# A change to a kernel

A Trainium2 kernel in raw Bass. Each change is traced through the code before it is run; then its result is given, and at the end why.

## The inputs

From the reference program:

~~~python
D_MODEL = 1024
BATCH = 1
SEQ = 256
DEPTH = 1
N_HEADS_A = 8
HEAD_DIM = 64
N_KV_GROUPS = 2
Q_PER_GROUP = N_HEADS_A // N_KV_GROUPS
D_ATTN = N_HEADS_A * HEAD_DIM
D_KV = N_KV_GROUPS * HEAD_DIM
CMP_BLOCK = 32
CMP_STRIDE = 16
CMP_HIDDEN = 256
SLC_BLOCK = 64
N_SELECT = 16
N_LOCAL = 2
WINDOW = 512
Q_CHUNK = 128
ATTN_SCALE = HEAD_DIM ** -0.5
NEG = -1e30
FORCE_SCORE = 1e4
D_RNN = D_MODEL
N_RNN_BLOCKS = 16
RNN_BLOCK = D_RNN // N_RNN_BLOCKS
CONV_WIDTH = 4
LRU_C = 8.0
D_FF = 4 * D_MODEL
EPS = 1e-6
IN_SIZES = (D_ATTN, D_KV, D_KV, D_KV, D_KV, D_KV, D_KV, N_HEADS_A * 3, D_RNN, D_RNN, D_MODEL, D_MODEL)
IN_SPLITS = tuple(int(v) for v in np.cumsum(IN_SIZES)[:-1])
D_IN = int(sum(IN_SIZES))
DEPTH_2 = 2
Q_BLOCK = 128
RMS_EPS = 1e-6
NEG_INF = -1e30
A_HEADS = 8
A_LATENT = 256
IDX_HEADS = 8
IDX_DIM = 64
TOPK_MAX = 256
B_HEADS = 4
C_HEADS = 16
REL_BUCKETS = 32
REL_MAX_DIST = 128
REL_HEADS = A_HEADS + B_HEADS
PEER_HEADS = 8
PEER_QDIM = 256
PEER_NKEYS = 128
def setup_inputs(seed=0):
    out = dict(first_inputs(seed))
    for name, value in second_inputs(seed + 1).items():
        if name != "x":
            out[name + "_2"] = value
    return out
def setup_inputs(seed=0):
    import zlib
    import numpy as np
    out = dict(_drawn_inputs(seed))
    spreads = {}
    factors = {'norm1_w': 4.917,
     'cmp_pos_k': 8.0,
     'cmp_pos_v': 2.999,
     'conv_b': 3.28,
     'lru_b_a': 8.0,
     'lru_b_i': 8.0,
     'norm2_w': 2.669,
     'norm_mix_2': 5.18,
     'norm_ffn_2': 4.563,
     'norm_final_2': 2.794,
     'a_kv_norm_2': 8.0,
     'b_lambda_2': 2.811,
     'b_subln_2': 8.0}
    for name, (base, spread) in spreads.items():
        noise = np.random.default_rng([zlib.crc32(name.encode()), seed]).standard_normal(out[name].shape)
        drawn = base * np.exp(spread * noise) if base else spread * noise
        out[name] = __import__('jax').numpy.asarray(drawn.astype(out[name].dtype))
    for name, factor in factors.items():
        out[name] = (out[name] * factor).astype(out[name].dtype)
    return out
~~~

## The kernel

This version passes the check below. Parts that the changes do not touch are left out, as marked.

~~~python
import math
from contextlib import ExitStack
import concourse.bass as bass
from concourse import mybir
F32 = mybir.dt.float32
U32 = mybir.dt.uint32
ACT = mybir.ActivationFunctionType
ALU = mybir.AluOpType
AX = mybir.AxisListType
P = 128
S = 256
NT = S // P
D = 1024
KC = D // P
WRING = 4
ARING = 4
GRING = 16
ROUND = 8
NEG = -1e30
EPS = 1e-6
NCMP = 15
# ... lines 22 to 46 left out
SOURCE = list(range(UNITS))
# ... lines 48 to 62 left out
for _n, _w in [("ident", 128), ("mean", 128), ("mean128", 128), ("ones", 128), ("causal", 256),
               ("cmask", 32), ("cbias", 32), ("iota", 16), ("ind", 16), ("flip", 128), ("buckets", 384)]:
# ... lines 65 to 69 left out
PER = 2 * SLOTS
# ... lines 71 to 82 left out
PLACES = [places(lead) for lead in LEADS]
V_AT = [{i: p for p, (kind, i) in enumerate(made) if kind == "v"} for made in PLACES]
# ... lines 85 to 106 left out
AHEAD = 6
# ... lines 108 to 110 left out
def build(nc, x_dram, c_row, ada, weights, small, vecs, cons, experts_u, experts_v, out):
    ctx = ExitStack()
    with ctx:
# ... lines 114 to 117 left out
        def sem(name):
            return ctx.enter_context(nc.semaphore(name))
# ... lines 120 to 123 left out
        W = sb("W", [P, GRING * D])
# ... lines 125 to 129 left out
        relrow = sb("relrow", [P, 384])
# ... lines 131 to 138 left out
        mx = sb("mx", [P, 2, 8])
        sums = sb("sums", [P, 2, 8])
        facs = sb("facs", [P, 2, 8])
        VT = sb("VT", [P, 4 * 512])
        G = sb("G", [P, NT, 24])
        sel = [Z[:, u * S:(u + 1) * S] for u in (44, 28)]
        work = Z[:, 42 * S:44 * S].rearrange("p (t s) -> p t s", t=2)
        m8 = sb("m8", [P, NT, 8])
        wi = sb("wi", [P, NT, 8])
        tiny = sb("tiny", [P, 64])
        lrow = crow[:, 0:S]
        idx = crow[:, S:S + NT * SLOTS].bitcast(U32)
        dots = crow[:, 2 * S:2 * S + NT * SLOTS]
        gate = crow[:, 3 * S:3 * S + NT * SLOTS]
        psL = ps("psL", [P, 4, 512])
        psS = ps("psS", [P, 2, 512])
        psT = ps("psT", [P, 512])
        psO = ps("psO", [P, 512])
        reld = nc.dram_tensor("rel_rows", [12, 384], F32, kind="Internal").ap()
        def V(name, a=0, b=None):
            b = a + 1 if b is None else b
            return vec[:, VEC[name] + a:VEC[name] + b]
        def C(name, w, parts=P, a=0):
            return con[0:parts, CON[name] + a:CON[name] + a + w]
        def zu(u, n=1, parts=slice(0, P)):
            return Z[parts, u * S:(u + n) * S]
        def chunk(t, k, n=1):
            return t[:, k * S:(k + n) * S]
        def toks(t, u, T, parts=slice(0, P), w=P):
            return t[parts, u * S + T * P:u * S + T * P + w]
        def hid(kv, m):
            a = 1024 + (kv * 2 + m) * 32
            return W[:, a:a + 30]
        bias0, bias1 = bias[:, 0:12 * P], bias[:, 12 * P:]
        aring = W[:, 8 * D:(8 + ARING) * D].rearrange("p (a d) -> p a d", a=ARING)
        h_t = [Z[:, (29 + 4 * T) * S:(33 + 4 * T) * S] for T in range(NT)]
        acc = [Z[:, (37 + 4 * T) * S:(41 + 4 * T) * S] for T in range(NT)]
# ... lines 176 to 180 left out
            if l == 0 and T == 0:
                return Z[:, 33 * S:41 * S], [Z[:, u * S:(u + 1) * S] for u in (41, 42, 43, 20, 21, 22, 23)]
            return bias[:, 0:8 * S], [bias[:, u * S:(u + 1) * S] for u in range(8, 15)]
        def tile_of(t, u, n, T):
            return t[:, u * S:(u + n) * S].rearrange("p (c s) -> p c s", s=S)[:, :, T * P:(T + 1) * P]
        first_place = tiny[:, 16:32]
        cprob, kcT, VTc = W[:, 1280:1536], W[:, 1536:1552], W[:, 1664:1792]
        Wt = [W[:, i * KC * S:(i + 1) * KC * S] for i in (1, 6, 2, 7)]
        ident = C("ident", P)
        diag = [C("flip", P, a=i * P) for i in range(4)] + [relrow[:, i * P:(i + 1) * P] for i in range(3)]
        pacc = psL[:, 2:4, :]
        hps = psL[:, 0:2, :].rearrange("p b n -> p (b n)")
        beside = (psO, psT)
        LATE = ("even1", "odd0", "odd1")
        x_in, vec_in, con_in, small_in = sem("x_in"), sem("vec_in"), sem("con_in"), sem("small_in")
# ... lines 196 to 202 stand in the diff
            sem(n) for n in ("sq_ready", "ss_ready", "rv_ready", "rstd_ready", "n_ready"))
        dve_step, act_step = sem("dve_step"), sem("act_step")
        scores_ready, smax_ready, exp_done, p_ready = (
            sem(n) for n in ("scores_ready", "smax_ready", "exp_done", "p_ready"))
        pt_ready, pt_copied, o_ready, o_copied = (
            sem(n) for n in ("pt_ready", "pt_copied", "o_ready", "o_copied"))
        turned, turn_taken = sem("turned"), sem("turn_taken")
        gates_ready = sem("gates_ready")
        flat_ready, kv2_ready, kv2_taken = (sem(n) for n in ("flat_ready", "kv2_ready", "kv2_taken"))
        hid_turned, hid_ready = sem("hid_turned"), sem("hid_ready")
        cs_ready, csub_ready, cexp_ready, cp_ready, cpt_ready = (
            sem(n) for n in ("cs_ready", "csub_ready", "cexp_ready", "cp_ready", "cpt_ready"))
        xc_ready, lru_act, lru_dve, h_ready = (sem(n) for n in ("xc_ready", "lru_act", "lru_dve", "h_ready"))
        mean_in = sem("mean_in")
        sig_ready, hsq_ready, pair_ready = sem("sig_ready"), sem("hsq_ready"), sem("pair_ready")
        ckv_sq, ckv_ss, ckv_ready = sem("ckv_sq"), sem("ckv_ss"), sem("ckv_ready")
        lam_in, lam_sum, lam_exp = sem("lam_in"), sem("lam_sum"), sem("lam_exp")
        li_ready, li_relu, li_added, sel_ready = (
            sem(n) for n in ("li_ready", "li_relu", "li_added", "sel_ready"))
        od_sq, od_ss, od_rv, od_rstd, od_ready = (
            sem(n) for n in ("od_sq", "od_ss", "od_rv", "od_rstd", "od_ready"))
        f_act, f_ready = sem("f_act"), sem("f_ready")
        key_scores, key_taken, best_in, gexp = (
            sem(n) for n in ("key_scores", "key_taken", "best_in", "gexp"))
        idx_ready = sem("idx_ready")
        row_landed = [sem(f"row_landed{j}") for j in range(GRING)]
        row_dve, row_pe, act_ready, w_ready = (sem(n) for n in ("row_dve", "row_pe", "act_ready", "w_ready"))
        diag_ready, acc_taken = sem("diag_ready"), sem("acc_taken")
        h_held = sem("h_held")
        stored = sem("stored")
# ... lines 233 to 254 left out
        def score(kind, n, m, w):
            return psS[:, m, 0:w] if kind in LATE else (psL if m else psS)[:, n % 2, 0:w]
        def spread(n, j, of):
            return n * (j + 1) // of - n * j // of
        def hid_rows(kv):
            return W[0:2 * NCMP, 12288 + kv * S:12288 + (kv + 1) * S]
        def hid_bank(a):
            return psL[:, a, :] if a < 2 else psS[:, a - 2, :]
        def keys_of(T):
            return P * (T + 1)
        def causal(T):
            return con[:, CON["causal"] + P * (1 - T):CON["causal"] + S]
        def relbias(h, T, n=1):
            return bias0[:, h * P:(h + n) * P] if T == 0 else bias1[:, h * S:(h + n) * S]
        jobs = []
        for T in range(NT):
            for h in range(8):
                j, b = h % 4, h // 4
                rows = slice(64 * b, 64 * b + 64)
                jobs.append(dict(kind="nsa", T=T, rows=[rows, rows], q=[ZQ + j] * 2, k=[ZKS, ZKW],
                                 bias=causal(T), fac=G[:, T, 3 * h + 1:3 * h + 3],
# ... lines 276 to 278 left out
        for T in range(NT):
            for j in range(4):
                jobs.append(dict(kind="dsa", T=T, rows=[slice(0, 64), slice(64, 128)],
# ... lines 282 to 286 left out
            for h in range(4):
                jobs.append(dict(kind="diff", T=T, rows=[slice(0, 64), slice(64, 128)],
# ... lines 289 to 292 left out
        for T in range(NT):
            for j in range(8):
                jobs.append(dict(kind="forget", T=T, rows=[slice(0, 64), slice(64, 128)],
                                 q=[OQ + j] * 2, k=[OK + j] * 2, bias=causal(T), fac=None,
# ... lines 297 to 306 left out
            return KC * (n - (n > 2))
        NORM = {"even0": 4, "even1": 5, "odd0 mix": 6, "odd0": 7, "odd1 mix": 8, "odd1": 9, "final0": 10, "final1": 11}
        TURNS_PEER = {(0, 0): 11, (0, 1): 17, (1, 0): 23, (1, 1): 25}
        block = ctx.enter_context(nc.Block())
        @block.sync
        def _(sp):
            first = CON["ones"]
            sp.dma_start(con[:, 0:first], cons[:, 0:first]).then_inc(mean_in, 16)
            sp.dma_start(vec[:], vecs).then_inc(vec_in, 16)
            sp.dma_start(con[:, first:], cons[:, first:]).then_inc(con_in, 16)
            def unit(j, i):
                g = i * WRING + j
                if not isinstance(g, int) or g >= WRING:
                    sp.wait_ge(unit_done, g - WRING + 1)
                src = weights[SOURCE[g]] if isinstance(g, int) else weights[bass.ds(g, 1)].rearrange("a p n -> (a p) n")
# ... lines 322 to 335 stand in the diff
                    unit(j, i)
            for g in range(moved[0] * WRING, moved[1] * WRING):
                unit(g % WRING, g // WRING)
            with sp.Fori(moved[1], UNITS // WRING) as i:
                for j in range(WRING):
                    unit(j, i)
            for g in range(UNITS // WRING * WRING, UNITS):
                unit(g % WRING, g // WRING)
            def of_tile(t, c, n, T):
                return t[:, c * S:(c + n) * S].rearrange("p (c s) -> p c s", s=S)[:, :, T * P:(T + 1) * P]
            for T, c, n in ((0, 0, 8), (1, 0, 4), (1, 4, 4)):
                sp.wait_ge(n_ready, n_at(NORM[f"final{T}"]) + c + n)
                sp.dma_start(of_tile(out, c, n, T), of_tile(N, c, n, T)).then_inc(stored, 16)
            sp.wait_ge(stored, 48)
        @block.gpsimd
        def _(pool):
            def ada_load(j, i):
                if not isinstance(i, int):
                    pool.wait_ge(ada_used, i * ARING + j - ARING + 1)
                    src = ada[bass.ds(i * ARING + j, 1)].rearrange("a p n -> (a p) n")
                else:
                    src = ada[j]
                pool.dma_start(aring[:, j, :], src).then_inc(ada_landed[j], 16)
# ... lines 359 to 364 left out
            for n in range(4 * PER):
                kind, i = PLACES[n // PER][n % PER]
                t = n // PER
                for part, (head, _) in enumerate(PARTS[t]):
                    if kind == "u" and i == head * TOPK:
# ... lines 370 to 374 left out
                pool.indirect_dma_start(
                    W[:, slot * D:(slot + 1) * D], None, experts_u if kind == "u" else experts_v,
                    bass.IndirectOffsetOnAxis(ap=idx[:, at:at + 1], axis=0)
                ).then_inc(row_landed[slot], 16)
        @block.tensor
        def _(pe):
            def mm(o, l, r, first=True, last=True):
                return pe.matmul(o, l, r, start=first, stop=last)
# ... lines 383 to 386 left out
            def rows(n):
# ... lines 388 to 392 left out
                for p in range(stream["place"], upto):
# ... lines 394 to 402 left out
                    for b in range(2):
                        m = mm(pacc[:, b, :], diag[(count - 1) % len(diag)],
                               W[:, slot * D + b * 512:slot * D + (b + 1) * 512], first, last)
                    m.then_inc(row_pe, 1)
                stream["place"] = max(stream["place"], upto)
            def project(name, rhs, cols=S, chunks=None):
                if OUT0[name]:
                    pe.wait_ge(out_taken, OUT0[name])
                def unit(j, i):
# ... lines 412 to 414 left out
                    for k in range(KC):
                        if chunks is not None and isinstance(i, int) and i == j == 0:
                            pe.wait_ge(n_ready, chunks + k + 1)
                        m = mm(psL[:, j % 4, 0:cols], w[:, k * P:(k + 1) * P], rhs(k), k == 0, k == KC - 1)
                    m.then_inc(unit_done, 1)
                rounds(pe, N_OUT[name], unit, peel=chunks is not None)
            def project_beside(name, rhs, before, after, units=None, chunks=None):
                pe.wait_ge(out_taken, OUT0[name])
                for j in units or range(N_OUT[name]):
# ... lines 424 to 428 left out
                    for k in range(KC):
                        if chunks is not None and j == 0:
                            pe.wait_ge(n_ready, chunks + k + 1)
                        m = mm(beside[j % 2][:, 0:P], w[:, k * P:(k + 1) * P], rhs(k), k == 0, k == KC - 1)
                    m.then_inc(unit_done, 1)
                    rows(after(j))
            def in2_unit(u):
# ... lines 436 to 444 left out
                for k in range(KC):
                    m = mm(psL[:, 2 + u % 2, 0:S], w[:, k * P:(k + 1) * P], chunk(N, k), k == 0, k == KC - 1)
                m.then_inc(unit_done, 1)
            def lru_unit(a):
                pe.wait_ge(xc_ready, KC)
                w = weights_at(pe, "lru", a)
                for k in range(KC):
                    o = a * KC + k
                    pe.wait_ge(out_taken, OUT0["lru"] + o - 1)
                    m = mm(psL[:, 2 + o % 2, 0:S], w[:, k * P:(k + 1) * P], Wt[0][:, k * S:(k + 1) * S])
                    m.then_inc(h_ready if k < KC - 1 else unit_done, 1)
            def norm_sum(n, T=None, sq=N):
                for k in range(KC):
                    pe.wait_ge(sq_ready, n * KC + k + 1)
                    m = mm(psO[:, 0:S] if T is None else psS[:, 0, 0:P], C("mean", P),
                           chunk(sq, k) if T is None else toks(sq, k, T), k == 0, k == KC - 1)
                m.then_inc(ss_ready, 1)
            def attention(kind):
                js = JOBS[kind]
                if kind in ("even1", "odd0", "odd1"):
                    pe.wait_ge(key_taken, {"even1": 4, "odd0": 8, "odd1": 12}[kind])
                def scores(jb):
                    n, T = jb["n"], jb["T"]
                    if kind in LATE:
# ... lines 469 to 471 left out
                    w = keys_of(T)
                    for m in range(2):
                        r = jb["rows"][m]
                        o = score(kind, n, m, w)
                        last = mm(o, toks(Z, jb["q"][m], T, r), toks(Z, jb["k"][m], 0, r, w),
                                  True, jb["kind"] != "forget")
                        if jb["kind"] == "forget":
                            h = jb["head"][m]
                            last = mm(o, N[r, h * P:(h + 1) * P], toks(Z, OF, 0, r, w), False, True)
                    last.then_inc(scores_ready, 1)
                def turn_maps(jb):
# ... lines 483 to 487 left out
                    for m in range(2):
                        for kt in range(T + 1):
                            last = pe.transpose(psT[:, at * P:(at + 1) * P],
# ... lines 491 to 493 left out
                def values(jb):
# ... lines 495 to 498 left out
                    for slot in sorted(set(jb["slot"])):
                        parts = [(m, kt) for m in range(2) if jb["slot"][m] == slot for kt in range(T + 1)]
                        o = psO[:, slot * P:(slot + 1) * P]
                        for a, (m, kt) in enumerate(parts):
                            at = m * (T + 1) + kt
                            last = mm(o, jb["v"][m](kt), PT[:, n % 2, at * P:(at + 1) * P], a == 0,
                                      a == len(parts) - 1 and jb["cmp"] is None)
                        if jb["cmp"] is not None:
                            c = jb["cmp"]
                            last = mm(o, VTc[0:NCMP, 0:P], W[0:NCMP, 6144 + c * P:6144 + (c + 1) * P],
# ... lines 509 to 512 left out
                for a, jb in enumerate(js):
# ... lines 514 to 516 left out
                    if kind == "nsa":
# ... lines 518 to 523 left out
                    values(jb)
                    rows(1)
            def turn(pairs, tile=psT):
                if turns[0]:
                    pe.wait_ge(turn_taken, turns[0])
                for o, src in pairs:
                    last = pe.transpose(o, src, ident)
                last.then_inc(turned, 1)
                turns[0] += 1
            pe.wait_ge(mean_in, 16)
            norm_sum(0)
            pe.wait_ge(vec_in, 16)
            pe.wait_ge(con_in, 16)
            mm(psT[0:12, 0:384], vec[0:32, VEC["rel"]:VEC["rel"] + 12], C("buckets", 384, 32)
               ).then_inc(relrow_ready, 1)
# ... lines 539 to 549 stand in the diff
            pe.wait_ge(gates_ready, 1)
# ... lines 551 to 557 stand in the diff
                    for u in range(2):
                        w = weights_at(pe, "cmp", 4 * kv + 2 * m_ + u)
                        for k in range(KC):
                            i = 8 * u + k
                            m = mm(hid_bank(kv)[0:30, m_ * P:(m_ + 1) * P],
                                   W[:, kv * 512 + i * 30:kv * 512 + (i + 1) * 30], w[:, k * P:(k + 1) * P],
                                   i == 0, i == 15)
                        m.then_inc(unit_done, 1)
            in2_unit(4)
            pe.wait_ge(out_taken, OUT0["cmp"] + 2)
            for kv in range(2):
                for m_ in range(2):
                    m = pe.transpose(psS[:, 0, (kv * 2 + m_) * 32:(kv * 2 + m_) * 32 + 30],
                                     hid_rows(kv)[:, m_ * P:(m_ + 1) * P], C("ident", 30, 30))
            m.then_inc(hid_turned, 1)
# ... lines 573 to 575 left out
            for m_ in range(2):
                mm(psO[:, 0:30], wsm[:, m_ * P:(m_ + 1) * P], hid(0, m_), m_ == 0, m_ == 1)
            for g in range(2):
                for m_ in range(2):
                    m = mm(psO[0:NCMP, 64 + g * 64:128 + g * 64], hid(1, m_)[:, g * NCMP:(g + 1) * NCMP],
# ... lines 581 to 586 left out
            for T in range(NT):
                for h in range(8):
                    j, b = h % 4, h // 4
                    r = slice(64 * b, 64 * b + 64)
                    m = mm((psT if b else psO)[:, (T * 4 + j) * 16:(T * 4 + j) * 16 + NCMP], toks(Z, ZQ + j, T, r),
# ... lines 592 to 605 left out
            for u in range(4):
                w = weights_at(pe, "upattn", u)
                for b in range(2):
# ... lines 609 to 611 left out
                    for k in range(4):
                        m = mm(psL[:, o % 4, 0:S], w[:, (b * 4 + k) * P:(b * 4 + k + 1) * P], chunk(AT, k),
# ... lines 614 to 625 left out
            def mlp2_unit(j, i):
# ... lines 627 to 629 left out
                for k in range(KC):
                    m = mm(psL[:, j // 4, 0:S], w[:, k * P:(k + 1) * P], chunk(Z, (j % 4) * 8 + k),
# ... lines 632 to 634 left out
            for k in range(KC):
                pe.wait_ge(sq_ready, 2 * KC + 2 * k + 1)
                m = mm(psO[:, 0:S], C("mean", P), chunk(N, k), k == 0, k == KC - 1)
# ... lines 638 to 640 left out
                m = mm(psT[:, 0:S], C("mean", P), chunk(AT, k), k == 0, k == KC - 1)
# ... lines 642 to 644 left out
            turn([(psT[:, T * P:(T + 1) * P], toks(Z, EWI, T)) for T in range(NT)])
            pe.wait_ge(lam_in, 1)
            pe.wait_ge(rstd_ready, 4)
            mm(psO[:, 256:258], C("ones", P, 64), tiny[0:64, 0:2]).then_inc(lam_sum, 1)
            def ein2_unit(u):
                w = weights_at(pe, "ein2", u)
                pe.wait_ge(out_taken, OUT0["ein2"] + u - 3)
                for k in range(KC):
                    m = mm(psL[:, u % 4, 0:S], w[:, k * P:(k + 1) * P], chunk(N, k), k == 0, k == KC - 1)
# ... lines 654 to 658 left out
            for k in range(2):
                m = mm(psO[:, 0:S], C("mean", P), AT[:, k * S:(k + 1) * S], k == 0, k == 1)
            m.then_inc(ckv_ss, 1)
            for T in range(NT):
                for h in range(8):
# ... lines 664 to 667 left out
                    mm(psS[:, n % 2, 0:keys_of(T)], toks(Z, EQI + h // 2, T, r),
                       toks(Z, EKI, 0, r, keys_of(T))).then_inc(li_ready, 1)
# ... lines 670 to 672 left out
            for kt in range(NT):
                turn([(psT[:, h * P:(h + 1) * P], toks(Z, EVB + h, kt)) for h in range(4)])
            pe.wait_ge(ckv_ready, 2)
            w = weights_at(pe, "ukv", 0)
            for o in range(4):
                for k in range(2):
                    m = mm(psL[:, o, 0:S], w[:, (o * 2 + k) * P:(o * 2 + k + 1) * P], chunk(Z, ECKV + k),
# ... lines 680 to 682 left out
            for kt in range(NT):
                pe.wait_ge(out_taken, OUT0["ukv"] + kt + 1)
                for k in range(2):
                    m = mm(psL[:, kt, 0:512], toks(Z, ECKV + k, kt), w[:, k * 512:(k + 1) * 512],
# ... lines 687 to 692 left out
            def even(T):
# ... lines 694 to 696 left out
                mm(psO[:, 0:512], C("mean128", P), N[:, 0:512]).then_inc(od_ss, 1)
# ... lines 698 to 700 left out
            def peer(l, T, norm):
                norm_sum(norm, T)
                rows(1)
                def scores_of_keys(name, q):
# ... lines 705 to 707 left out
                    for a in range(4):
                        hp = q * 4 + a
                        m = mm(psS[:, n % 2, a * P:(a + 1) * P], query(l, T, hp),
                               wsm[:, 384 + (l * 2 + hp % 2) * P:384 + (l * 2 + hp % 2 + 1) * P])
                    m.then_inc(key_scores, 1)
                for half, name in enumerate((f"pq{l}{T}a", f"pq{l}{T}b")):
# ... lines 714 to 725 left out
                    if half == 0:
                        for q in range(2):
                            turn([(psT[:, a * P:(a + 1) * P], toks(N, q * 4 + a, T)) for a in range(4)])
# ... lines 729 to 732 left out
            def peer_out(l, T):
                pe.wait_ge(acc_taken, l * NT + T + 1)
                for q in range(2):
                    turn([(psT[:, a * P:(a + 1) * P], acc[T][:, (q * 4 + a) * P:(q * 4 + a + 1) * P])
                          for a in range(4)])
            def odd(T):
# ... lines 739 to 745 left out
                for q in range(2):
                    turn([(psT[:, a * P:(a + 1) * P], toks(Z, OV + q * 4 + a, T)) for a in range(4)])
# ... lines 748 to 765 left out
        def _(dve):
# ... lines 767 to 775 left out
            def tt(o, a, b, op):
                return dve.tensor_tensor(o, a, b, op)
# ... lines 778 to 781 left out
            def project_copy(name, n, dst):
                rounds(dve, n, lambda j, i: unit_out(
                    name, j, i, lambda p, j, i: dve.tensor_copy(dst[:, bass.ds(i * 8 * S + j * S, S)], p)))
            def beside_nsa(a):
# ... lines 786 to 798 left out
                if a == 9:
                    dve.wait_ge(lru_act, 3)
                    link(tt(Wt[1][:], Wt[3][:], Wt[3][:], ALU.mult))
                if a == 10:
                    stt(Wt[2][:], Wt[1][:], 1.0, Wt[2][:], ALU.add, ALU.mult).then_inc(lru_dve, 1)
                if a == 12:
                    dve.wait_ge(lru_act, 4)
                    link(tt(Wt[2][:], Wt[2][:], Wt[0][:], ALU.mult))
# ... lines 807 to 811 left out
                if a == 15:
                    tt(Wt[1][:], Wt[1][:], zu(ZGR, 8), ALU.mult).then_inc(lru_dve, 1)
# ... lines 814 to 816 left out
            def rows(n):
# ... lines 818 to 821 left out
                for r in range(stream["done"], min(stream["done"] + n, NROUND)):
                    for p in range(r * ROUND, (r + 1) * ROUND):
                        kind, i = PLACES[t][p]
                        who, count = FREED[t * PER + p]
                        slot, col = SLOT[t * PER + p], T * SLOTS + i
                        row = W[:, slot * D:(slot + 1) * D]
                        for g in range(SLOTS // CHUNK):
                            if V_AT[t][g * CHUNK] - AHEAD == p:
# ... lines 830 to 833 left out
                                tt(g_, g_, dots[:, at:at + CHUNK], ALU.mult).then_inc(w_ready, 1)
                        if kind == "v" and i % CHUNK == 0:
# ... lines 836 to 839 left out
                        if kind == "u":
# ... lines 841 to 852 left out
            def rows_end():
# ... lines 854 to 860 left out
                tt(a_, pacc, a_, ALU.add).then_inc(acc_taken, 1)
# ... lines 862 to 873 left out
            def norm(n, wcol, shift=None, T=None):
# ... lines 875 to 878 left out
                link(ts(var[:, 0:w], psO[:, 0:w] if T is None else psS[:, 0, 0:w], EPS, None, ALU.add))
# ... lines 880 to 882 left out
            def scaled(dst, src, wcol, r, shift):
                def shifted(k):
                    ts(dst(k), dst(k), mod[:, shift + k:shift + k + 1], None, ALU.add).then_inc(n_ready, 1)
                for k in range(KC):
                    m = stt(dst(k), src(k), wcol(k), r, ALU.mult, ALU.mult)
# ... lines 888 to 898 left out
            def attention(kind):
                js = JOBS[kind]
                def front(jb):
                    n, T, b = jb["n"], jb["T"], jb["n"] % 2
                    w = keys_of(T)
# ... lines 904 to 907 left out
                    b3 = jb["bias"] if jb["kind"] == "dsa" else jb["bias"][:, None, :].to_broadcast([P, 2, w])
                    if kind in LATE:
                        ins = stt(s3, psS[:, :, 0:w], -0.125, b3, ALU.mult, ALU.subtract)
                    else:
                        for m in range(2):
                            ins = stt(s3[:, m, :], score(kind, n, m, w), -0.125, b3[:, m, :], ALU.mult, ALU.subtract)
                    link(ins)
                    if jb["kind"] == "dsa":
                        link(tt(s3, s3, sel[T][:, None, 0:w].to_broadcast([P, 2, w]), ALU.subtract))
                    dve.tensor_reduce(mx[:, b, 0:2], s3, AX.X, ALU.min).then_inc(smax_ready, 1)
                def scale(jb):
                    n, T, b = jb["n"], jb["T"], jb["n"] % 2
                    w = keys_of(T)
                    dve.wait_ge(exp_done, n + 1)
                    link(dve.reciprocal(facs[:, b, 0:2], sums[:, b, 0:2]))
                    if jb["fac"] is not None:
                        m = 2 - jb["fac"].shape[1]
                        link(tt(facs[:, b, m:2], facs[:, b, m:2], jb["fac"], ALU.mult))
# ... lines 926 to 936 left out
                for a, jb in enumerate(js):
# ... lines 938 to 942 left out
                    if kind == "nsa":
                        beside_nsa(a)
                    else:
                        rows(1)
                take(js[-1])
            turns = [0]
            def turn_take(o, src):
                dve.wait_ge(turned, turns[0] + 1)
                turns[0] += 1
                dve.tensor_copy(o, src).then_inc(turn_taken, 1)
            def ada_unit(slot, o, used):
                dve.wait_ge(ada_landed[slot], used)
                dve.scalar_tensor_tensor(out=aring[:, slot, :], in0=aring[:, slot, :], scalar=1.0, in1=crow[:],
                                         op0=ALU.mult, op1=ALU.mult, accum_out=mod[:, bass.ds(o, 1)]
                                         ).then_inc(ada_used, 1)
# ... lines 958 to 964 stand in the diff
                ada_unit(j % ARING, i * 8 + j, (i * 2 + j // ARING + 1) * 16)
            rounds(dve, 13, in_and_ada)
            for o in range(13, 16):
                ada_unit(o % ARING, o, (o // ARING + 1) * 16)
            dve.wait_ge(lru_act, 1)
            link(ts(tiny[:, 32:40], V("lam", 0, 8), -1.0, 0.0, ALU.mult, ALU.max))
            link(tt(tiny[:, 32:40], tiny[:, 32:40], tiny[:, 40:48], ALU.add))
# ... lines 972 to 984 stand in the diff
                for odd in range(2):
                    r = slice(64 * odd, 64 * odd + 64)
                    z = Z[r, u * S:(u + 2) * S].rearrange("p (g n a) -> p a g n", g=2, a=16)
                    f = W[r, kv * 512:kv * 512 + 480].rearrange("p (i g n) -> p i g n", i=16, g=2)
                    for late in range(2):
                        src = z[:, odd::2, :, late:late + NCMP]
                        b = vec[r, VEC[pos] + late * 8:VEC[pos] + late * 8 + 8]
                        for g in range(2):
                            m = tt(f[:, late * 8:late * 8 + 8, g, :], src[:, :, g, :],
                                   b[:, :, None].to_broadcast([64, 8, NCMP]), ALU.add)
                        m.then_inc(flat_ready, 1)
            dve.wait_ge(turned, 2)
            turns[0] += 1
            dve.tensor_copy(G[:], psT[:, 0:2 * P].rearrange("p (t c) -> p t c", t=2)[:, :, 0:24]).then_inc(turn_taken, 1)
            dve.wait_ge(hid_turned, 1)
            dve.tensor_copy(W[:, 1024:1152].rearrange("p (a n) -> p a n", n=32)[:, :, 0:30],
                            psS[:, 0, 0:128].rearrange("p (a n) -> p a n", n=32)[:, :, 0:30]).then_inc(hid_ready, 1)
# ... lines 1002 to 1007 left out
            po3 = [t[:, 0:128].rearrange("p (c n) -> p c n", n=16)[:, :, 0:NCMP] for t in (psO, psT)]
            def c_t(name, T, n=8):
                a = CON[name] + T * 16
                return con[:, a:a + NCMP][:, None, :].to_broadcast([P, n, NCMP])
# ... lines 1012 to 1017 left out
            tt(cp3, cp3, tiny[:, 0:16][:, :, None].to_broadcast([P, 16, NCMP]), ALU.subtract).then_inc(csub_ready, 1)
            dve.wait_ge(cexp_ready, 1)
            for T in range(NT):
                m = tt(cp3[:, T * 8:T * 8 + 8, :], cp3[:, T * 8:T * 8 + 8, :], c_t("cmask", T), ALU.mult)
# ... lines 1022 to 1026 left out
            for T in range(NT):
                g = G[:, T, :].rearrange("p (h b) -> p h b", b=3)[:, :, 0]
                m = tt(tiny[:, 16 + 8 * T:24 + 8 * T], tiny[:, 16 + 8 * T:24 + 8 * T], g, ALU.mult)
            link(m)
            tt(cp3, cp3, tiny[:, 16:32][:, :, None].to_broadcast([P, 16, NCMP]), ALU.mult).then_inc(cp_ready, 1)
            dve.wait_ge(cpt_ready, 1)
            for q in range(2):
                dve.tensor_copy(W[0:NCMP, 6144 + q * 1024:6144 + (q + 1) * 1024].rearrange("p (b n) -> p b n", b=2),
                                (psS if q else psL)[0:NCMP, 0:2, :]).then_inc(kv2_taken, 1)
# ... lines 1036 to 1044 left out
            for o in range(8):
                dve.wait_ge(unit_done, UNIT0["uprnn"] + o + 1)
                link(stt(zu(ZGB + o), zu(ZGB + o), 1.0, psL[:, o % 4, 0:S], ALU.add, ALU.mult))
                tt(chunk(N, o), chunk(N, o), zu(ZGB + o), ALU.add).then_inc(out_taken, 1)
            residual("out")
            norm(1, lambda k: V("norm2", k))
            def square_and_ada(j, i):
                dve.wait_ge(vec_in, 16)
                dve.wait_ge(out_taken, OUT0["mlp1"] + i * 8 + j + 1)
                z = Z[:, bass.ds(i * 8 * S + j * S, S)]
                tt(z, z, z, ALU.mult).then_inc(hsq_ready, 1)
# ... lines 1056 to 1058 left out
            for o in range(8):
                for a in range(64 + 4 * o, 68 + 4 * o):
                    ada_unit(a % ARING, a, (a // ARING + 1) * 16)
                if o == 7:
                    dve.wait_ge(ada_used, 96)
                    link(tt(mod[:], mod[:], V("ada_b", 0, 96), ALU.add))
# ... lines 1065 to 1070 left out
                    link(tt(amul[:, 0:KC], amul[:, 0:KC], V("final1", 0, 8), ALU.mult))
                dve.wait_ge(unit_done, UNIT0["mlp2"] + 4 * o + 4)
                tt(chunk(X, o), psL[:, o % 2, 0:S], chunk(X, o), ALU.add).then_inc(out_taken, 1)
# ... lines 1074 to 1077 left out
            link(tt(var[:, 0:S], psT[:, 0:S], var[:, S:2 * S], ALU.add))
# ... lines 1079 to 1087 left out
            tt(tiny[0:64, 0:2], vec[0:64, VEC["blam"]:VEC["blam"] + 4:2], vec[0:64, VEC["blam"] + 1:VEC["blam"] + 4:2],
               ALU.mult).then_inc(lam_in, 1)
            ts(first_place[:, 0:8], C("iota", 8), 8.0, 8.0, ALU.mult, ALU.add)
            link(ts(first_place[:, 8:16], C("iota", 8, a=8), 64.0, None, ALU.add))
# ... lines 1092 to 1095 left out
            ts(wi[:], psT[:, 0:2 * P].rearrange("p (t c) -> p t c", t=2)[:, :, 0:8], 8.0 ** -0.5, None, ALU.mult
               ).then_inc(turn_taken, 1)
            dve.wait_ge(lam_exp, 1)
            link(tt(tiny[:, 59:60], tiny[:, 57:58], tiny[:, 56:57], ALU.subtract))
# ... lines 1100 to 1107 left out
            def select(T):
                s = sel[T][:, 0:keys_of(T)]
# ... lines 1110 to 1112 left out
                link(ts(s, s, -2e38, NEG, ALU.is_gt, ALU.mult))
            dve.wait_ge(turn_taken, turns[0])
            for T in range(NT):
                w = keys_of(T)
                for h in range(8):
                    n = T * 8 + h
                    dve.wait_ge(li_relu, n + 1)
                    src = work[:, n % 2, 0:w]
                    if h == 0:
                        m = ts(sel[T][:, 0:w], src, wi[:, T, h:h + 1], None, ALU.mult)
                    else:
                        m = stt(sel[T][:, 0:w], src, wi[:, T, h:h + 1], sel[T][:, 0:w], ALU.mult, ALU.add)
                    m.then_inc(li_added, 1)
                    dve.wait_ge(li_added, n + 1)
                link(tt(sel[T][:, 0:w], sel[T][:, 0:w], causal(T), ALU.add))
                if T == 0:
                    select(0)
            for kt in range(NT):
                turn_take(VT[:, 1024 + kt * 512:1024 + (kt + 1) * 512], psT[:])
            for o in range(4):
                if o < 3:
                    dve.wait_ge(h_ready, 14 + o + 1)
                else:
                    dve.wait_ge(unit_done, UNIT0["ukv"] + 1)
                dve.tensor_copy(zu(24 + o), psL[:, o, 0:S]).then_inc(out_taken, 1)
            for kt in range(NT):
                if kt == 0:
                    dve.wait_ge(h_ready, 18)
# ... lines 1141 to 1147 stand in the diff
                link(ts(var[:, 0:512], psO[:, 0:512], EPS, None, ALU.add))
                dve.reciprocal(rstd[:, 0:512], var[:, 0:512]).then_inc(od_rv, 1)
                dve.wait_ge(od_rstd, T + 1)
                o = tile_of(AT, 4, 4, T)
                link(stt(o, o, V("subln"), rstd[:, 0:512].rearrange("p (c s) -> p c s", c=4), ALU.mult, ALU.mult))
                ts(o, o, 1.0 - LAM_INIT, None, ALU.mult).then_inc(od_ready, 1)
                residual(f"eout{T}", 16, T)
                peer(0, T, NORM[f"even{T}"])
            def peer(l, T, n):
                rows(1)
                norm(n, lambda k: amul[:, (2 * l + 1) * KC + k:(2 * l + 1) * KC + k + 1], shift=l * 48 + 24, T=T)
                before, first, second = BESIDE[l, T]
                rows(before)
                turns[0] += 2
                g = l * NT + T
# ... lines 1163 to 1186 left out
            def gate_in(g, part):
                h, n, gt, count = gate_of(g, part)
                best = scratch(g // NT, g % NT)[1][3][:, h * TOPK:(h + n) * TOPK].rearrange("p (q n) -> p q n", q=n)
                tt(gt, best, best[:, :, 0:1].to_broadcast([P, n, 16]), ALU.subtract).then_inc(best_in, 1)
            def gate_out(g, part):
# ... lines 1192 to 1195 left out
                link(tt(gt, gt, tiny[:, h:h + n][:, :, None].to_broadcast([P, n, 16]), ALU.mult))
            def search(l, T, part, rounds_):
# ... lines 1198 to 1216 left out
                def best16(src, v, ix, cnt):
                    for a in range(cnt):
                        m = dve.max(out=v[:, a, 0:8], in_=src[:, a, :])
                    link(m)
                    between()
                    for a in range(cnt):
                        dve.max_index(out=ix[:, a, 0:8], in_max=v[:, a, 0:8], in_values=src[:, a, :])
                    between()
                    for a in range(cnt):
                        m = dve.match_replace(out=src[:, a, :], in_to_replace=v[:, a, 0:8],
                                              in_values=src[:, a, :], imm_value=-3e38)
                    link(m)
                    between()
                    for a in range(cnt):
                        m = dve.max(out=v[:, a, 8:16], in_=src[:, a, :])
                    link(m)
                    between()
                    for a in range(cnt):
                        m = dve.max_index(out=ix[:, a, 8:16], in_max=v[:, a, 8:16], in_values=src[:, a, :])
# ... lines 1236 to 1242 left out
                tt(cand[:, :, 0:16], v0[:, :, 0:1].to_broadcast([P, nh, 16]), v1, ALU.add)
                tt(cand[:, :, 16:72].rearrange("p h (i j) -> p h i j", j=8),
                   v0[:, :, 1:8][:, :, :, None].to_broadcast([P, nh, 7, 8]),
                   v1[:, :, 0:8][:, :, None, :].to_broadcast([P, nh, 7, 8]), ALU.add)
                link(tt(cand[:, :, 72:80], v0[:, :, 8:16], v1[:, :, 0:1].to_broadcast([P, nh, 8]), ALU.add))
# ... lines 1248 to 1253 left out
                tt(step[:, :, 1:16], f4[:, :, 0, 1:16], f4[:, :, 0, 0:15], ALU.subtract)
# ... lines 1255 to 1257 left out
                link(tt(sides[:, 0:H], place, low, ALU.subtract))
                stt(sides[:, 0:H], place, 16.0, sides[:, 0:H], ALU.is_lt, ALU.mult)
                link(stt(low, place, 72.0, low, ALU.is_lt, ALU.mult))
                link(tt(low, low, sides[:, 0:H], ALU.add))
                for side in range(2):
# ... lines 1263 to 1265 left out
                    link(tt(picks, pick[:, :, :, None].to_broadcast([P, nh, 16, 16]),
                            marks[:, None, None, :].to_broadcast([P, nh, 16, 16]),
                            ALU.is_equal if side else ALU.is_ge))
                    between()
                    link(tt(picks, picks, numbers[:, :, None, :].to_broadcast([P, nh, 16, 16]), ALU.mult))
# ... lines 1271 to 1278 left out
            def peer_out(l, T):
                gcol = l * 48 + 40
                for q in range(2):
                    dve.wait_ge(turned, turns[0] + 1)
                    turns[0] += 1
                    for a in range(4):
                        k = q * 4 + a
                        m = stt(toks(X, k, T), psT[:, a * P:(a + 1) * P], mod[:, gcol + k:gcol + k + 1],
# ... lines 1287 to 1290 left out
            def odd(T):
# ... lines 1292 to 1303 left out
                link(tt(f, f, row, ALU.subtract))
                if T:
                    link(tt(f[:, 0:1], f[:, 0:1], tiny[:, 61:62], ALU.add))
# ... lines 1307 to 1317 left out
                for h in range(16):
                    m = ts(N[:, h * P:(h + 1) * P], row, C("ind", 1, P, h), None, ALU.mult)
# ... lines 1320 to 1335 left out
        def _(act):
# ... lines 1337 to 1348 left out
            def rows(n):
# ... lines 1350 to 1352 left out
                for r in range(stream["done"], min(stream["done"] + n, NROUND)):
                    for p in range(r * ROUND, (r + 1) * ROUND):
                        kind, i = PLACES[t][p]
                        who, count = FREED[t * PER + p]
                        col = t % NT * SLOTS + i
                        if kind == "u" and i % CHUNK == CHUNK - 1:
# ... lines 1359 to 1363 left out
                        kind, i = PLACES[t][p + AHEAD]
# ... lines 1365 to 1388 left out
            def attention(kind):
                js = JOBS[kind]
                def exps(jb):
                    n, b = jb["n"], jb["n"] % 2
                    w = keys_of(jb["T"])
# ... lines 1394 to 1400 left out
                def turned_maps(jb):
# ... lines 1402 to 1406 left out
                    f(PT[:, n % 2, 0:w], psT[:, 0:w], ACT.Copy).then_inc(pt_copied, 1)
                exps(js[0])
                for a, jb in enumerate(js):
# ... lines 1410 to 1412 left out
                    if kind == "nsa":
# ... lines 1414 to 1418 left out
            def lru_gate(a):
                dst, bname = ((Wt[1], "b_a"), (Wt[2], "b_i"))[a]
                act.wait_ge(lru_dve, 1)
                for k in range(KC):
# ... lines 1423 to 1426 left out
                    f(dst[:, k * S:(k + 1) * S], psL[:, 2 + k % 2, 0:S], ACT.Tanh, bias=V(bname, k), scale=0.5
# ... lines 1428 to 1443 left out
                        m = f(Wt[2][:, c], Wt[1][:, c], ACT.Tanh, scale=tiny[:, 40 + k:41 + k], bias=tiny[:, 40 + k:41 + k])
                    m.then_inc(lru_act, 1)
                if a == 9:
                    act.wait_ge(out_taken, OUT0["in2c"] + 2)
                    f(zu(ZGA, 8), zu(ZGA, 8), ACT.Tanh, scale=0.5).then_inc(sig_ready, 1)
                if a == 11:
                    act.wait_ge(lru_dve, 3)
                    f(Wt[2][:], Wt[2][:], ACT.Sqrt, scale=0.25).then_inc(lru_act, 1)
            act.dma_start(X[:], x_dram).then_inc(x_in, 16)
            act.dma_start(crow[:], c_row.partition_broadcast(P)).then_inc(c_in, 16)
            norm(0, [(x_in, 16)] * KC)
            act.dma_start(wsm[:], small).then_inc(small_in, 16)
            act.wait_ge(vec_in, 16)
            act.wait_ge(c_in, 16)
            f(crow[:], crow[:], ACT.Silu).then_inc(csil_ready, 1)
# ... lines 1459 to 1464 stand in the diff
            for kv in range(2):
# ... lines 1466 to 1471 stand in the diff
            take_in2(range(8, IN2_BEFORE))
            attention("nsa")
            act.wait_ge(out_taken, OUT0["in2c"] + 10)
            f(zu(ZGB, 8), zu(ZGB, 8), ACT.Tanh, scale=0.5).then_inc(sig_ready, 1)
            norm(1, outputs_of("out"), sq=Z)
            rounds(act, 32, lambda j, i: (
                act.wait_ge(vec_in, 16), act.wait_ge(unit_done, UNIT0["mlp1"] + i * 8 + j + 1),
                f(Z[:, bass.ds(i * 8 * S + j * S, S)], psL[:, j % 4, 0:S], ACT.Relu).then_inc(out_taken, 1)))
            for k, (done, count) in enumerate(outputs_of("mlp2")):
                act.wait_ge(done, count)
                f(chunk(N, k), chunk(X, k), ACT.Square).then_inc(sq_ready, 1)
                f(chunk(AT, k), chunk(X, k), ACT.Square, scale=V("final1", k)).then_inc(sq_ready, 1)
            for half in range(2):
                act.wait_ge(rv_ready, 3 + half)
                f(rstd[:, half * S:(half + 1) * S], var[:, half * S:(half + 1) * S], ACT.Sqrt).then_inc(rstd_ready, 1)
# ... lines 1487 to 1497 left out
            for n in range(16):
# ... lines 1499 to 1501 left out
                w = keys_of(n // 8)
                f(work[:, n % 2, 0:w], psS[:, n % 2, 0:w], ACT.Relu, scale=0.125).then_inc(li_relu, 1)
# ... lines 1504 to 1506 left out
            def turn_take(o, src):
                act.wait_ge(turned, turns[0] + 1)
                turns[0] += 1
                f(o, src, ACT.Copy).then_inc(turn_taken, 1)
            def peer(l, T, n, name):
# ... lines 1512 to 1514 left out
                def keys(q):
                    act.wait_ge(key_scores, g * 4 + q + 1)
                    f(sc8[:, q * 512:(q + 1) * 512], psS[:, q % 2, :], ACT.Copy).then_inc(key_taken, 1)
                for half, name in enumerate((f"pq{l}{T}a", f"pq{l}{T}b")):
# ... lines 1519 to 1529 left out
                    if half == 0:
                        for q in range(2):
                            turn_take(h_t[T][:, q * 512:(q + 1) * 512], psT[:])
# ... lines 1533 to 1563 left out
            def odd(T):
# ... lines 1565 to 1570 left out
                for q in range(2):
                    turn_take(VT[:, T * D + q * 512:T * D + (q + 1) * 512], psT[:])
# ... lines 1573 to 1590 left out
def kernel(**a):
# ... lines 1592 to 1601 left out
        for start, count, place in parts:
# ... lines 1603 to 1640 left out
        for T in range(NT):
# ... lines 1642 to 1673 left out
    cons = {
        "ident": np.eye(P, dtype=f), "flip": np.ascontiguousarray(np.eye(P, dtype=f)[::-1]), "mean": np.full((P, P), 1 / D, f), "mean128": np.full((P, P), 1 / P, f),
        "ones": np.ones((P, P), f),
        "causal": np.concatenate([np.zeros((P, P), f), np.where(k <= q, 0, NEG).astype(f)], 1),
        "cmask": cmask, "cbias": np.where(cmask > 0, 0, NEG).astype(f),
# ... lines 1679 to 1689 left out
    aps = {k: nc.dram_tensor(k, v.shape, F32, kind="ExternalInput").ap() for k, v in ins.items()}
    out = nc.dram_tensor("out", (P, KC * S), F32, kind="ExternalOutput").ap()
# ... lines 1692 to 1695 left out
~~~

## The check

Each version is built for the chip and then run in the instruction-level simulator with its race detector on. The run must end, and the outputs must be finite and agree with the reference within bounds. A version can fail by a data race, a semaphore race, a deadlock, NaN or inf, wrong values, a read of memory that it has not written, or a refusal by the build. The simulator fills memory that was never written with NaN and refuses most reads of bytes that still belong to an earlier tile.

## Change 1, to the kernel above

~~~diff
--- before.py
+++ after.py
@@ -196,7 +196,7 @@
         landed = [sem(f"unit_landed{i}") for i in range(WRING)]
         unit_done, out_taken = sem("unit_done"), sem("out_taken")
         relrow_ready, relrow_copied, rel_stored = sem("relrow_ready"), sem("relrow_copied"), sem("rel_stored")
-        rel_loaded, flipped, bias_ready = sem("rel_loaded"), sem("flipped"), sem("bias_ready")
+        rel_loaded = sem("rel_loaded")
         c_in, csil_ready, ada_used = sem("c_in"), sem("csil_ready"), sem("ada_used")
         ada_landed = [sem(f"ada_landed{i}") for i in range(ARING)]
         sq_ready, ss_ready, rv_ready, rstd_ready, n_ready = (
@@ -322,14 +322,6 @@
                 sp.dma_start(wring[j][:], src).then_inc(landed[j], 16)
             for j in range(WRING):
                 unit(j, 0)
-            sp.wait_ge(relrow_copied, 1)
-            sp.dma_start(reld, relrow[0:12, :]).then_inc(rel_stored, 16)
-            sp.wait_ge(rel_stored, 16)
-            for T in range(NT):
-                w = keys_of(T)
-                src = bass.AP(tensor=reld.tensor, offset=P - T * P, ap=[[1, P], [384, 12], [1, w]])
-                dst = W[:, T * 12 * P:T * 12 * P + 12 * w]
-                sp.dma_start(dst.rearrange("p (h w) -> p h w", h=12), src).then_inc(rel_loaded, 16)
             moved = UNIT0["lru"] // WRING, -(-UNIT0["upattn"] // WRING)
             with sp.Fori(1, moved[0]) as i:
                 for j in range(WRING):
@@ -539,11 +531,6 @@
             project("in", lambda k: chunk(N, k), chunks=n_at(0))
             in2_unit(0)
             in2_unit(1)
-            pe.wait_ge(rel_loaded, 32)
-            for n in range(9):
-                if n >= 2:
-                    pe.wait_ge(bias_ready, n - 1)
-                mm(psS[:, n % 2, :], C("flip", P), W[:, n * 512:(n + 1) * 512]).then_inc(flipped, 1)
             pe.wait_ge(out_taken, OUT0["in"] + 13)
             turn([(psT[:, (2 * a + kt) * P:(2 * a + kt + 1) * P], toks(Z, u, kt))
                   for a, u in enumerate((ZVS, ZVW)) for kt in range(NT)])
@@ -551,7 +538,6 @@
             turn([(psT[:, T * P:(T + 1) * P], toks(Z, ZG, T)) for T in range(NT)])
             in2_unit(2)
             in2_unit(3)
-            pe.wait_ge(bias_ready, 9)
             for kv in range(2):
                 pe.wait_ge(flat_ready, 4 * kv + 4)
                 for m_ in range(2):
@@ -958,7 +944,8 @@
             dve.wait_ge(vec_in, 16)
             norm(0, lambda k: V("norm1", k))
             dve.wait_ge(relrow_ready, 1)
-            dve.tensor_copy(relrow[0:12, :], psT[0:12, 0:384]).then_inc(relrow_copied, 1)
+            dve.tensor_copy(relrow[0:12, 0:S], psT[0:12, 0:S])
+            dve.memset(relrow[0:12, S:384], NEG).then_inc(relrow_copied, 1)
             dve.wait_ge(csil_ready, 1)
             def in_and_ada(j, i):
                 unit_out("in", j, i, lambda p, j, i: dve.tensor_copy(Z[:, bass.ds(i * 8 * S + j * S, S)], p))
@@ -972,13 +959,6 @@
             ts(V("b_a", 0, 16), V("b_a", 0, 16), 0.5, None, ALU.mult)
             ts(tiny[:, 40:48], tiny[:, 32:40], 4.0, None, ALU.mult)
             ts(tiny[:, 48:56], tiny[:, 32:40], -4.0, None, ALU.mult).then_inc(lru_dve, 1)
-            for n in range(9):
-                dve.wait_ge(flipped, n + 1)
-                T = n // 3 > 0
-                w = keys_of(T)
-                dst = bias1[:, (n - 3) * 512:(n - 2) * 512] if T else bias0[:, n * 512:(n + 1) * 512]
-                tt(dst.rearrange("p (h w) -> p h w", w=w), psS[:, n % 2, :].rearrange("p (h w) -> p h w", w=w),
-                   causal(T)[:, None, :].to_broadcast([P, 512 // w, w]), ALU.add).then_inc(bias_ready, 1)
             dve.wait_ge(out_taken, OUT0["in"] + 13)
             turn_take(VT[:, 0:512], psT[:])
             for kv, (u, pos) in enumerate(((ZKC, "pos_k"), (ZVC, "pos_v"))):
@@ -1141,7 +1121,7 @@
                 else:
                     dve.wait_ge(unit_done, UNIT0["ukv"] + 2)
                 dve.tensor_copy(VT[:, kt * 512:(kt + 1) * 512], psL[:, kt, :]).then_inc(out_taken, 1)
-            dve.wait_ge(bias_ready, 9)
+            dve.wait_ge(rel_loaded, 32)
             def even(T):
                 attention(f"even{T}")
                 dve.wait_ge(od_ss, T + 1)
@@ -1459,6 +1439,8 @@
             link(f(tiny[:, 40:48], V("lam", 0, 8), ACT.Abs))
             link(f(tiny[:, 40:48], tiny[:, 40:48], ACT.Exp, scale=-1.0))
             f(tiny[:, 40:48], tiny[:, 40:48], ACT.Ln, bias=1.0).then_inc(lru_act, 1)
+            act.wait_ge(relrow_copied, 1)
+            act.dma_start(reld, relrow[0:12, :]).then_inc(rel_stored, 16)
             act.wait_ge(out_taken, OUT0["in"] + 13)
             f(zu(ZG), zu(ZG), ACT.Sigmoid).then_inc(gates_ready, 1)
             take_in2(range(0, 4))
@@ -1466,6 +1448,12 @@
                 act.wait_ge(unit_done, UNIT0["cmp"] + 4 * kv + 4)
                 f(hid_rows(kv), hid_bank(kv)[0:30, 0:S], ACT.Gelu_apprx_tanh).then_inc(out_taken, 1)
             take_in2(range(4, 8))
+            act.wait_ge(rel_stored, 16)
+            for T in range(NT):
+                w = keys_of(T)
+                src = bass.AP(tensor=reld.tensor, offset=S - 1 - T * P, ap=[[-1, P], [384, 12], [1, w]])
+                dst = bias1 if T else bias0
+                act.dma_start(dst.rearrange("p (h w) -> p h w", h=12), src).then_inc(rel_loaded, 16)
             act.wait_ge(csub_ready, 1)
             cp3 = cprob.rearrange("p (c n) -> p c n", n=16)[:, :, 0:NCMP]
             f(cp3, cp3, ACT.Exp).then_inc(cexp_ready, 1)
~~~

### Trace

1. The hunks, in order.
 - Semaphores: `flipped` and `bias_ready` go; `rel_loaded` stays.
 - SP: the wait on `relrow_copied`, the store to `reld`, the wait on `rel_stored` and two loads into `W[:, 0:4608]` go.
 - PE: the wait `rel_loaded` 32 and nine flip matmuls into `psS` banks 0 and 1 go.
 - PE: `pe.wait_ge(bias_ready, 9)` before the compression units goes.
 - DVE: `relrow[0:12, 0:S]` is copied from `psT`, and `relrow[0:12, 256:384]` is set to NEG.
 - DVE: the nine adds from `psS` into `bias0`/`bias1` go.
 - DVE: before `even`, the wait becomes `rel_loaded` 32.
 - ACT: waits for `relrow_copied`, stores `reld`.
 - ACT: after `take_in2(range(4, 8))`, waits for `rel_stored`, then loads straight into `bias0` and `bias1` with partition step -1 on the DRAM side.

2. Index arithmetic. Does the new load give the same element as load plus flip? Old: `W[p,h,j] = reld[h, 128 - 128T + p + j]`; the flip matmul replaces p by 127-p, giving `reld[h, 255 - 128T - p + j]`. New: offset `S - 1 - T*P` with `[-1, P]` gives 255 - 128T - p + j. At T=0, p=0, j=0: 255 in both. At T=1, p=64, j=100: 255-128-64+100 = 163 in both. At T=1, p=127, j=0: 0 in both. Identical.

3. Bounds on `reld`, row length 384. T=0, w=128: smallest 255-127 = 128, largest 255+127 = 382. T=1, w=256: smallest 0, largest 127+255 = 382. With h=11 the largest flat index is 11*384+382 = 4606, below 4608. No address falls outside the tensor or leaves its row.

4. The causal mask. The removed add put in `causal(T)`, NEG where k > q. Key j is allowed when j <= 128T + p, that is when 255 - 128T - p + j <= 255. So every masked element has index 256 or above, exactly the columns set by `dve.memset(relrow[0:12, S:384], NEG)`. Index 255 (the diagonal) is the last copied column. The old masked value was bucket value plus -1e30, which in fp32 is -1e30 for ordinary values. Values agree, and the bucket columns 256 to 383 that `psT` still receives are no longer needed.

5. Destination layout. `bias0` is 12*128 = 1536 columns and `bias1` starts at 12*P. `relbias` reads `bias0[:, h*P:...]` and `bias1[:, h*S:...]`; the new destination is `(h w)` with h=12 and w=128 or 256. T=0 fills 1536 columns, T=1 fills 3072. Same places as the nine 512-column adds (three for T=0, six for T=1). Shapes on both sides are [128, 12, w].

6. The DMA itself. Are the operands legal? The SBUF side has the partitions in dim 0 and contiguous rows of w, as the Trainium skill's DMA page demands; the -1 step stands only on the DRAM side, outermost, where addresses are plain. The last dim is contiguous, so runs are 512 or 1024 bytes, 1536 runs per load, over 16 engines 96 each, far below 65,535. No cast, no accumulate, queue of ACT. The Trainium skill does not say that a negative DRAM step in a DMA is refused or allowed; that remains a residual risk. No fault is shown by the code.

7. `relrow` written by two DVE instructions with one increment. Is the copy covered by `relrow_copied`? The two write disjoint columns and neither reads the other, so there is no read-after-write between them. The PSUM page of the Trainium skill states that VectorE's queue is strict FIFO and that an engine-attached update fires on completion of its instruction. Completion of the memset therefore follows the copy in that queue. The kernel's `flat_ready` group, with the increment on only the last `tt`, has the same form. The `psT` read: PE's next `psT` write is the turn after `out_taken` OUT0["in"]+13, increments which DVE makes after this copy. Ordered.

8. Store and load through DRAM. ACT waits `relrow_copied` 1, stores with `rel_stored` +16, waits `rel_stored` 16 and only then issues the loads. The full 16 means landed, so `reld` is written before read. Both loads add to `rel_loaded`; the sole printed wait is for 32, the sum of both, so no partial count of one stands in for the other.

9. Deadlock. ACT's new wait on `relrow_copied` stands after `csil_ready` and after the `Ln` that increments `lru_act`. DVE reaches the relrow copy after norm 0, which needs from ACT only its own norm 0, and `relrow_ready` from PE, whose matmul follows `norm_sum(0)` and the input waits. None depends on the later ACT instructions. DVE's wait `csil_ready` is met earlier on ACT. The wait `rel_stored` depends only on a DMA. ACT then goes on to `csub_ready`. No cycle.

10. Removed waits and what they guarded. Was `bias_ready` 9 on PE also guarding `psS` or `psL`? It held `psS` banks until DVE had read the flips; the flips are gone, and the next printed `psS` writer is the hid transpose. PE still waits `flat_ready` 4 and 8 (two `odd` by two `late` per kv gives 4 each), and these increments come later in DVE's queue than the removed adds did, so any DVE work it implied is still implied. `hid_bank(0)` and `(1)` are `psL` banks 0 and 1, freed by DVE's reads of the "in" outputs, which precede the flat adds.

11. The stale `W` bytes. Columns 0 to 4607 of `W` used to hold finite relative rows; now they start unwritten. Does a printed read cover a byte nobody writes? The flat view is written in columns 0:480 of each 512, and the matmuls read `kv*512 + i*30` up to 480. Both partition halves are written by `odd` 0 and 1. `hid` copies and reads 30 of 32. `cprob` is handled as `[:, :, 0:NCMP]`, and the `psS`/`psL` copies take rows `0:NCMP`; the transposes between are left out, as are the `kcT` and `VTc` writes. `VTc` and `W[.., 6144..]` are read over rows `0:NCMP`. `Wt[0]` is read by lru units behind `xc_ready`. What is printed closes; the transposes' extents are unseen.

12. Readers and reuse of the bias. DVE waits `rel_loaded` 32 before `even`, and DVE's `front` is the printed reader of `jb["bias"]`. Later reuse of `bias` as search scratch comes in peer work that follows DVE's attention, hence after the landing. `relrow` is reused as `diag`; its writer is left out, but DVE passes `cexp_ready`, which ACT gives only after `rel_stored` 16, so a writer after that point follows the store's read.

13. Neighbours on ACT. The store falls between `Ln` on `tiny` and `Sigmoid` on `ZG`; the loads between in2 copies and `Exp` on `cprob`. None touches `relrow`, `reld` or `bias`.

14. Weighing. No printed line gives a fault: index, mask, layout and order all agree. The riskiest access is the reversed DRAM load into `bias1`, closed for values by 255 - 128T - p + j within 0 to 382 and for order by `dve.wait_ge(rel_loaded, 32)`. What remains is the builder's view of a -1 DRAM step, and the unseen transposes over formerly filled `W`. The forecast is a pass.

Verdict before the run: it passes the check (chance of passing: 82 in 100).

### Result

The version was refused by the build.

~~~text
ValueError: I-14273: neuron-cc cannot compile the DMA traced at kernel.py:1456. Its source access pattern on rel_rows is [[-1, 128], [384, 12], [1, 128]] ([step, count] in elements, after Bass reshaped it to match the other side), starting at element 255. Dim 0 has a step of -1, and only a later dim may step backwards through DRAM. Issue one DMA for each step of dim 0, or copy in forward order and reorder afterwards (a matmul with a flipped identity reverses the partitions of finite values).
  line 1681, in kernel: r = run_bass_kernel_spmd(nc, [ins], core_ids=[0])
~~~

## Trying a fix

The message refuses the T=0 load on ACT's queue: its source on `rel_rows` starts at element 255 with dim 0 as `[-1, 128]`, and only a later dim may step backwards through DRAM. The line is `src = bass.AP(... ap=[[-1, P], [384, 12], [1, w]])` of change 1; T=1 runs the same line and has the same slip. Step 6 left this step open as a risk without calling it a fault. One repair is a positive step per partition that still yields index 255 - 128T - p + j. Storing the twelve rows once per partition, 4608 elements apart, gives it: copy p begins at 4608p, so stepping 4608 - 1 = 4607 lands p elements earlier inside copy p. The flip matmuls stay removed, and each run of w stays contiguous, unlike a reversal moved into the last dim.

~~~diff
--- before.py
+++ after.py
@@ -155,5 +155,5 @@
         psT = ps("psT", [P, 512])
         psO = ps("psO", [P, 512])
-        reld = nc.dram_tensor("rel_rows", [12, 384], F32, kind="Internal").ap()
+        reld = nc.dram_tensor("rel_rows", [P, 12 * 384], F32, kind="Internal").ap()
         def V(name, a=0, b=None):
             b = a + 1 if b is None else b
@@ -1441,5 +1441,6 @@
             f(tiny[:, 40:48], tiny[:, 40:48], ACT.Ln, bias=1.0).then_inc(lru_act, 1)
             act.wait_ge(relrow_copied, 1)
-            act.dma_start(reld, relrow[0:12, :]).then_inc(rel_stored, 16)
+            copies = bass.AP(tensor=reld.tensor, offset=0, ap=[[384, 12], [12 * 384, P], [1, 384]])
+            act.dma_start(copies, relrow[0:12, :][:, None, :].to_broadcast([12, P, 384])).then_inc(rel_stored, 16)
             act.wait_ge(out_taken, OUT0["in"] + 13)
             f(zu(ZG), zu(ZG), ACT.Sigmoid).then_inc(gates_ready, 1)
@@ -1452,5 +1453,5 @@
             for T in range(NT):
                 w = keys_of(T)
-                src = bass.AP(tensor=reld.tensor, offset=S - 1 - T * P, ap=[[-1, P], [384, 12], [1, w]])
+                src = bass.AP(tensor=reld.tensor, offset=S - 1 - T * P, ap=[[12 * 384 - 1, P], [384, 12], [1, w]])
                 dst = bias1 if T else bias0
                 act.dma_start(dst.rearrange("p (h w) -> p h w", h=12), src).then_inc(rel_loaded, 16)
~~~

All DRAM steps are now positive. Inside copy p the index runs from 0 to 382, so no read leaves its row; the largest address is 127*4607 + 11*384 + 382 - 127 + 127 - 127 = 589,568 + 127 = 589,695, below 589,824. `rel_stored` 16 still precedes both loads. New risks are the zero-step SBUF source of the store, and faults hidden until now: left-out writers of `relrow`, or reads of `W` bytes no longer filled. A pass is more likely than not. Chance of passing: 74 in 100.

The patched version passed the check.

The run confirms that the build takes the new source pattern and the zero-step store, in the simulator with its race detector and not on a chip. The patch cures the fault for the check and gives up a small DRAM tensor: 589,824 elements instead of 4,608, all written by the store. The forecast's sum "382 - 127 + 127 - 127" is 127 short; 127*4607 + 11*384 + 382 gives 589,695. One forward DMA per partition would be another mend.

## Why change 1 failed

The deciding rule comes from the build's message: a DRAM pattern may step backwards in a later dim, but not in dim 0, which here is matched to the SBUF partitions. Before the change the loads walked forwards with `[1, P]`, and the matmul with `C("flip", P)` reversed the partitions afterwards; that is what protected these lines.

On a chip. The build refuses this version, so no program exists and nothing reaches a chip.

The trace in hindsight. Step 6 is where the forecast failed. It singled out the right operand and wrote that the -1 step stands "only on the DRAM side, outermost, where addresses are plain", then that no fault is shown. It assumed that a plain address makes a backward outermost step legal. The printed code gave a hint: nine matmuls with `C("flip", P)` served only to reverse partitions, which a backward load would have made needless. That suggests, without proving, a refusal. Step 14 named the step as a leftover risk, but its "No printed line gives a fault" is false.

Step 7's conclusion agrees with the later run: the first build stopped before any race check, but the patched version keeps the same copy and memset and passed with the race detector on. The comparison with the `flat_ready` group is not a proof. The index sums of steps 2 to 5 hold when recounted for the version they trace.

To carry over. When a change gives a DMA a hand-built DRAM access pattern, for instance in place of a flip of partitions, check the sign of dim 0's step as well as the bounds: the build refuses a backward step there. Storing the data once per partition and stepping one element less than the distance between copies gives the same skew with positive steps.
